# A change to a kernel

A Trainium2 kernel in Tile for eight cores. Each change is traced through the code before it is run; then its result is given, and at the end why.

## The inputs

From the reference program:

~~~python
D_MODEL = 1024
BATCH = 1
SEQ = 2048
DEPTH = 1
GRID_W = 64
CTX_LEN = 256
N_MIXERS = 2
N_A_LAYERS = (DEPTH + N_MIXERS - 1) // N_MIXERS
N_B_LAYERS = DEPTH // N_MIXERS
EPS = 1e-6
HG_EXPAND = 128
HG_HEADS = D_MODEL // HG_EXPAND
HG_DK = HG_EXPAND
HG_DV = D_MODEL // HG_HEADS
HG_F = HG_HEADS * HG_DK
CHUNK = 64
D_RNN = D_MODEL
LRU_BLOCKS = 4
LRU_BW = D_RNN // LRU_BLOCKS
LRU_CONV_W = 4
LRU_C = 8.0
D_FF = 2816
FFN_CONV_W = 3
kernel_name = "hybrid_hgrn2_rglru_convffn_prefix_dit"
_drawn_inputs = setup_float32
def setup_float32(seed: int = 0) -> dict:
    key = jax.random.key(0)
    ks = iter(jax.random.split(key, 32))
    nrm = lambda shape, s: jax.random.normal(next(ks), shape, jnp.float32) * s
    D = D_MODEL
    a0 = jax.random.uniform(next(ks), (N_B_LAYERS, 2, D_RNN), jnp.float32, 0.9, 0.999)
    sig = a0 ** (1.0 / LRU_C)
    lam = jnp.log(sig) - jnp.log1p(-sig)
    return {
        "x": nrm((BATCH, SEQ, D), 1.0),
        "c": nrm((BATCH, D), 1.0),
        "ctx": nrm((BATCH, CTX_LEN, D), 1.0),
        "c_ctx": nrm((D,), 1.0),
        "w_ada": nrm((DEPTH, D, 6 * D), D ** -0.5),
        "b_ada": nrm((DEPTH, 6 * D), 0.02),
        "norm_g": 1.0 + nrm((DEPTH, 2, D), 0.02),
        "hg_w_in": nrm((N_A_LAYERS, D, 5 * D), D ** -0.5),
        "hg_lb_logits": nrm((N_A_LAYERS + 1, 2, HG_F), 0.1),
        "hg_gnorm": 1.0 + nrm((N_A_LAYERS, HG_DV), 0.02),
        "hg_w_out": nrm((N_A_LAYERS, D, D), D ** -0.5),
        "lru_w_in": nrm((N_B_LAYERS, D, 2 * D_RNN), D ** -0.5),
        "lru_conv_w": nrm((N_B_LAYERS, LRU_CONV_W, D_RNN), LRU_CONV_W ** -0.5),
        "lru_conv_b": nrm((N_B_LAYERS, D_RNN), 0.02),
        "lru_wa": nrm((N_B_LAYERS, 2, LRU_BLOCKS, LRU_BW, LRU_BW), LRU_BW ** -0.5),
        "lru_ba": nrm((N_B_LAYERS, 2, D_RNN), 0.02),
        "lru_wx": nrm((N_B_LAYERS, 2, LRU_BLOCKS, LRU_BW, LRU_BW), LRU_BW ** -0.5),
        "lru_bx": nrm((N_B_LAYERS, 2, D_RNN), 0.02),
        "lru_lambda": lam,
        "lru_w_out": nrm((N_B_LAYERS, D_RNN, D), D_RNN ** -0.5),
        "ffn_w_up": nrm((DEPTH, D, 2 * D_FF), D ** -0.5),
        "ffn_conv_w": nrm((DEPTH, FFN_CONV_W, 2 * D_FF), FFN_CONV_W ** -0.5),
        "ffn_conv_b": nrm((DEPTH, 2 * D_FF), 0.02),
        "ffn_w_down": nrm((DEPTH, D_FF, D), D_FF ** -0.5),
        "final_g": 1.0 + nrm((D,), 0.02),
    }
def setup_float32(seed=0):
    import zlib
    import numpy as np
    out = dict(_drawn_inputs(seed))
    spreads = {}
    factors = {'ctx': 8.0,
     'c_ctx': 6.804,
     'norm_g': 3.368,
     'hg_lb_logits': 8.0,
     'hg_gnorm': 4.748,
     'ffn_conv_b': 5.261,
     'final_g': 2.82}
    for name, (base, spread) in spreads.items():
        noise = np.random.default_rng([zlib.crc32(name.encode()), seed]).standard_normal(out[name].shape)
        drawn = base * np.exp(spread * noise) if base else spread * noise
        out[name] = __import__('jax').numpy.asarray(drawn.astype(out[name].dtype))
    for name, factor in factors.items():
        out[name] = (out[name] * factor).astype(out[name].dtype)
    return out
def setup_inputs():
    return {k: jnp.asarray(v).astype(jnp.bfloat16) for k, v in setup_float32(0).items()}
~~~

## The kernel

This version passes the check below. Parts that the changes do not touch are left out, as marked.

~~~python
import numpy as np
from contextlib import ExitStack
from concourse import mybir
import concourse.bass as bass
from concourse.libnrt import PhysicalAddress, get_dma_mask_from_physical
from concourse.replica_groups import logical_to_physical_core_id
from concourse.masks import make_identity
AF = mybir.ActivationFunctionType
ALU = mybir.AluOpType
F32 = mybir.dt.float32
BF = mybir.dt.bfloat16
U16 = mybir.dt.uint16
D = 1024
KT = 8
NB = 4
C = 64
FF = 2816
NF = 22
EPS = 1e-6
GROUPS = [list(range(8))]
O_WOUT = 0
O_Q0 = 16384
O_OSRC = 40960
O_XT = 49280
O_HB = 53440
O_HC = 78016
O_WIN = 90304
O_Q1 = 53440
O_Q2 = 78016
O_ST = 100544
O_Q3 = 100544
O_WDN = 121024
O_TMP = 159424
O_WADA = 188448
O_H2 = 166080
O_AV = 170240
O_LAT = 40960
O_CT = 189760
FG = [(0, 6), (6, 6), (12, 5), (17, 5)]
BO = (0, -1, 1, 2, 3)
LNEXP = "natural_log_exp_and_others"
def input_shard_spec():
    return {}
def kernel(tc, ins, outs):
# ... lines 45 to 48 left out
    with es:
        def spool(name, bufs=1, **kw):
            return es.enter_context(tc.sbuf_pool(name=name, bufs=bufs, **kw))
# ... lines 52 to 54 left out
        class Reg:
            def __init__(self, base):
                self.o = base
            def tile(self, shape, dt, name):
                n = 1
                for q in shape[1:]:
                    n *= q
                n *= 2 if dt in (BF, U16) else 4
                n = (n + 31) // 32 * 32
                t = mp.tile(shape, dt, name=name, offset=self.o, bufs=1, tag=name)
                self.o += n
                return t
        class Rot:
            def __init__(self, base, specs, bufs=2):
                self.m, self.nb = {}, {}
                for nm, nb, *bf in specs:
                    self.m[nm] = (base, nb)
                    self.nb[nm] = bf[0] if bf else bufs
                    base += nb * self.nb[nm]
                self.end = base
            def tile(self, shape, dt, name, tag=None):
                o, nb = self.m[tag or name]
                return mp.tile(shape, dt, name=name, offset=o, bufs=self.nb[tag or name],
                               tag="rot_" + (tag or name))
        ident = cst.tile([128, 128], BF, name="ident")
        make_identity(nc, ident[:])
        ones = cst.tile([128, 128], BF, name="ones")
        pool.memset(ones[:], 1.0)
        epst = cst.tile([128, 1], F32, name="epst")
        pool.memset(epst[:], EPS)
        half = cst.tile([128, 1], F32, name="half")
        pool.memset(half[:], -0.5)
        DDPOOL = True
# ... lines 88 to 92 left out
        xt = ep.tile([128, 2, D], BF, name="xt")
# ... lines 94 to 97 left out
        vc = cst.tile([16, 128], BF, name="vc")
        act.dma_start(out=vc[0:8, :], in_=ins["c"].rearrange("o (k p) -> (o k) p", p=128))
        act.dma_start(out=vc[8:16, :], in_=ins["c_ctx"].rearrange("(k p) -> k p", p=128))
        wada = epw.tile([128, KT, 256], BF, name="wada")
        wadb = epw.tile([128, KT, 512], BF, name="wadb")
        wada_v = ins["w_ada"][0].rearrange("(k p) n -> p k n", p=128)
        act.dma_start(out=wada[:], in_=wada_v[:, :, bass.ds(apid * 256, 256)])
        ct = ep.tile([32, D], BF, name="ct")
        sp.dma_start(out=ct[:], in_=ins["ctx"][0].rearrange("(r t) d -> r t d", r=8)[bass.ds(pid, 1), :, :]
                     .rearrange("o t d -> (o t) d"))
        win = wr.tile([128, KT, 5, 128], BF, name="win")
        win_v = ins["hg_w_in"][0].rearrange("(k p) (s h n) -> s p k h n", p=128, s=5, h=8)
        def load_win(s):
            return sp.dma_start(out=win[:, :, s, :],
                                in_=win_v[s][:, :, bass.ds(pid, 1), :].rearrange("p k o n -> p k (o n)"))
        load_win(1)
        load_win(2)
        v1 = cst.tile([80, 128], BF, name="v1")
# ... lines 116 to 123 left out
        def after(dmas, inst):
            for d_ in dmas:
                tc.add_manual_dep(d_.ins, inst.ins.name,
                                  mybir.DependencyInfo(mybir.DependencyClass.Sync, mybir.DependencyReason.DATA),
                                  reason="order of the loads")
        act.preload_act_table_set(LNEXP)
        cps = pp.tile([128, 16], BF, name="cps", tag="tp", bufs=1)
        pe.transpose(cps[:], vc[:], ident[0:16, 0:16])
        cf = cst.tile([128, 16], F32, name="cf")
        dve.tensor_copy(out=cf[:], in_=cps[:])
        ce = cst.tile([128, 16], F32, name="ce")
# ... lines 135 to 137 left out
        csil = cst.tile([128, 16], BF, name="csil")
        dve.tensor_tensor(out=csil[:], in0=cf[:], in1=ce[:], op=ALU.mult)
        cs_v = csil[:].rearrange("p (s k) -> p k s", s=2)
        sq = ep.tile([128, D], BF, name="sq")
        sq2 = ep.tile([128, D], BF, name="sq2")
        ss = cst.tile([128, 3], F32, name="ss")
        rs = cst.tile([128, 3], F32, name="rs")
        xs = ep.tile([128, 2, D], BF, name="xs")
        cs = ep.tile([32, D], BF, name="cs")
        hs = ep.tile([128, NB, KT, C], BF, name="hs")
        hcs = ep.tile([128, KT, 32], BF, name="hcs")
        def norm_col(i, n):
            act.activation(out=rs[0:n, i:i + 1], in_=ss[0:n, i:i + 1], func=AF.Ln, scale=1.0 / D, bias=epst[0:n, :])
            act.activation(out=rs[0:n, i:i + 1], in_=rs[0:n, i:i + 1], func=AF.Exp, scale=-0.5)
        for i in range(2):
# ... lines 153 to 159 left out
            t = pp.tile([128, KT, 128], BF, name=f"xps{i}", tag="xp", bufs=1)
# ... lines 161 to 168 left out
        cxps = pp.tile([128, KT, 32], BF, name="cxps", tag="xp", bufs=1)
# ... lines 170 to 172 left out
        vps = pp.tile([128, 80], BF, name="vps", tag="tp", bufs=1)
        pe.transpose(vps[:, 0:69], v1[0:69, :], ident[0:69, 0:69])
        vec = cst.tile([128, 80], F32, name="vec")
        dve.tensor_copy(out=vec[:, 0:69], in_=vps[:, 0:69])
        gainv = vec[:, 68:69]
        msend = cst.tile([128, 6, 2], F32, name="msend")
        mrec1 = cst.tile([128, 8, 2, 2], F32, name="mrec1")
        mrec2 = cst.tile([128, 8, 4, 2], F32, name="mrec2")
        mps = pp.tile([128, 6, 2], F32, name="mps", tag="pj", bufs=4)
# ... lines 182 to 191 left out
        hb = [hp.tile([128, KT, 8, C], BF, name=f"hb{j}") for j in range(3)]
        hc = hp.tile([128, KT, 8, 32], BF, name="hc")
        hb.append(hp.tile([128, KT, 8, C], BF, name="hb3"))
# ... lines 195 to 202 left out
        shb = cst.tile([128, 2, KT], BF, name="shb")
        a1 = cst.tile([128, 2, KT], F32, name="a1")
# ... lines 205 to 209 left out
        after([load_win(s) for s in (0, 4)], a1i)
        after([sp.dma_start(out=wadb[:], in_=wada_v[:, :, bass.ds(pid * 512 + 2048, 512)])], a1i)
        xl = eq.tile([128, 2, D], BF, name="xl")
        sp.dma_start(out=xl[:], in_=ins["x"][0].rearrange("(r i p) d -> r p i d", r=8, p=128)[bass.ds(pid, 1)]
                     .rearrange("o p i d -> p (o i) d"))
        xh = eq.tile([2, D], BF, name="xh")
# ... lines 216 to 221 left out
        hm = cst.tile([128, 2], F32, name="hm")
        after([sp.dma_start(out=hm[:], in_=hmd[bass.ds(pid, 1), :, :].rearrange("o p t -> p (o t)"))], a1i)
        cw = cst.tile([88, 2, 128], BF, name="cw")
        cwv = ins["ffn_conv_w"][0].rearrange("t (m p) -> t m p", p=128)
        after([sp.dma_start(out=cw[0:44, 0, :], in_=cwv[0])], a1i)
        after([sp.dma_start(out=cw[44:88, 0, :], in_=cwv[1])], a1i)
        after([sp.dma_start(out=cw[0:44, 1, :], in_=cwv[2])], a1i)
        after([sp.dma_start(out=cw[44:88, 1, :], in_=ins["ffn_conv_b"][0].rearrange("(m p) -> m p", p=128))], a1i)
        fgb = cst.tile([128, D], BF, name="fgb")
        after([sp.dma_start(out=fgb[:], in_=ins["final_g"][:].partition_broadcast(128))], a1i)
        wout = Reg(O_WOUT).tile([128, KT, D], BF, name="wout")
        wout_v = ins["hg_w_out"][0].rearrange("(k p) n -> p k n", p=128)
        wup_v = ins["ffn_w_up"][0].rearrange("(k p) (s n) -> p s k n", p=128, s=2)
        wupq = [Reg(o).tile([128, 2, KT, n * 128], BF, name=f"wup{i}") for i, (o, (f0, n)) in
                enumerate(zip((O_Q0, O_Q1, O_Q2, O_Q3), FG))]
        wdn = Reg(O_WDN).tile([128, NF, D], BF, name="wdn")
        wdn_v = ins["ffn_w_down"][0].rearrange("(k p) n -> p k n", p=128)
        def load_up(i):
            f0, n = FG[i]
            r = []
            for s_ in range(2):
                for k in range(0, KT, 4):
                    r.append(sp.dma_start(out=wupq[i][:, s_, k:k + 4, :], in_=wup_v[:, s_, k:k + 4, f0 * 128:(f0 + n) * 128]))
            return r
        lm = cst.tile([128, 8], F32, name="lm")
# ... lines 247 to 251 left out
        lb = cst.tile([128, 2], F32, name="lb")
        omlb = cst.tile([128, 2], F32, name="omlb")
        nomlb = cst.tile([128, 2], F32, name="nomlb")
# ... lines 255 to 259 left out
        scm = Reg(O_OSRC + 6144).tile([128, 512], BF, name="scm")
# ... lines 261 to 263 left out
        for d in range(2):
            mt = cst.tile([128, 4, 128], BF, name=f"msk{d}")
# ... lines 266 to 284 left out
        E0 = cst.tile([128, 2, 36], F32, name="E0")
        E1T = cst.tile([128, 2, 36], F32, name="E1T")
        GAM = cst.tile([128, 2, 36], F32, name="GAM")
        vt = [st.tile([128, 2, 128], BF, name="vc_t")] + [st.tile([128, 4, 128], BF, name=f"vt{j}") for j in range(NB)]
        E1 = [[None] * NB for _ in range(2)]
        sbf = st.tile([128, 2, 32, 128], BF, name="sbf")
        sT = [[st.tile([128, 4, 128], BF, name=f"sT{d}{i}") for i in range(2)] for d in range(2)]
        kel = [kelr.tile([128, 512], BF, name=f"kel{d}") for d in range(2)]
# ... lines 293 to 297 left out
        g1 = cst.tile([128, KT], F32, name="g1")
        sh2 = cst.tile([128, KT], F32, name="sh2")
        a2 = cst.tile([128, KT], F32, name="a2")
        g2 = cst.tile([128, KT], F32, name="g2")
        cwt = cst.tile([128, 4, 44], F32, name="cwt")
        xT = Reg(O_XT).tile([128, KT, 258], BF, name="xT")
        g2d = Reg(O_WADA + 4096).tile([128, KT, 128], BF, name="g2d")
        g2b = cst.tile([128, D], BF, name="g2b")
        LT = {}
        def qg_mm():
            bps2 = LT["b"] = pp.tile([128, 8], F32, name="bps2", tag="xp", bufs=1)
            for s, col in ((0, 0), (4, 4)):
                for k in range(KT):
                    pe.matmul(bps2[:, col:col + 1], lhsT=win[:, k, s, :], rhs=shb[:, 0, k:k + 1],
                              start=(k == 0), stop=(k == KT - 1))
        def qg_scale():
            for s, col in ((0, 0), (4, 4)):
                dve.tensor_copy(out=biv[:, col:col + 1], in_=LT["b"][:, col:col + 1])
                for k in range(KT):
                    dve.tensor_scalar(out=win[:, k, s, :], in0=win[:, k, s, :], scalar1=a1[:, 0, k:k + 1], scalar2=None,
                                      op0=ALU.mult)
        def mods_late():
            mps2 = LT["m"] = pp.tile([128, 6, 2], F32, name="mps2", tag="xp", bufs=1)
            for m in range(2, 6):
                for k in range(KT):
                    pe.matmul(mps2[:, m, :], lhsT=wadb[:, k, (m - 2) * 128:(m - 1) * 128], rhs=cs_v[:, k, :],
                              start=(k == 0), stop=(k == KT - 1))
        def mods_send():
            dve.tensor_copy(out=msend[:, 2:6, :], in_=LT["m"][:, 2:6, :])
            with tc.collective(replica_groups=GROUPS, shared_outs=[mrec2[:]], sems=1, stream="m") as cc:
                inc = cc.remote_dma_broadcast_einops(mrec2[:], msend[:, 2:6, :], remote_sem=cc.sems[0],
                                                     repeat="R P M F -> S P R M F")
                cc.wait_inc(cc.sems[0], inc, acquire=[mrec2[:]])
        def g2_vec():
            m2 = mrec2[:].rearrange("p r m s -> p (r m) s")
            dve.tensor_tensor(out=g1[:], in0=m2[:, 0:8, 0], in1=vec[:, 32:40], op=ALU.add)
            dve.tensor_tensor(out=sh2[:], in0=m2[:, 8:16, 0], in1=vec[:, 40:48], op=ALU.add)
            dve.tensor_tensor(out=a2[:], in0=m2[:, 16:24, 0], in1=vec[:, 48:56], op=ALU.add)
            dve.scalar_tensor_tensor(out=a2[:], in0=a2[:], scalar=1.0, in1=vec[:, 8:16], op0=ALU.add, op1=ALU.mult)
            dve.tensor_tensor(out=g2[:], in0=m2[:, 24:32, 0], in1=vec[:, 56:64], op=ALU.add)
            for k in range(KT):
                dve.tensor_scalar(out=g2d[:, k, :], in0=ident[:], scalar1=g2[:, k:k + 1], scalar2=None, op0=ALU.mult)
        def g2_mm(hh):
            t = LT["g", hh] = pp.tile([128, 512], F32, name="g2p", tag="xp", bufs=1)
            pe.matmul(t[:], lhsT=ones[:], rhs=g2d[:, 4 * hh:4 * hh + 4, :], start=True, stop=True)
        def g2_cp(hh):
            dve.tensor_copy(out=g2b[:, hh * 512:hh * 512 + 512], in_=LT["g", hh][:])
        def x_t(i):
            t = LT["x", i] = pp.tile([128, KT, 128], BF, name="xtp", tag="xp", bufs=1)
            for k in range(KT):
                pe.transpose(t[:, k, :], xl[:, i, k * 128:(k + 1) * 128], ident[:])
        def x_tc(i):
            dve.tensor_copy(out=xT[:, :, 1 + 128 * i:129 + 128 * i], in_=LT["x", i][:])
        def x_halo():
            t = LT["h"] = pp.tile([128, KT, 2], BF, name="xtp2", tag="tp", bufs=1)
            for k in range(KT):
                pe.transpose(t[:, k, :], xh[:, k * 128:(k + 1) * 128], ident[0:2, 0:2])
        def x_halo_c():
            dve.tensor_copy(out=xT[:, :, 0:258:257], in_=LT["h"][:])
        def conv_vec(i):
            t = LT["c", i] = pp.tile([128, 88], BF, name="cwp", tag="tp", bufs=1)
            pe.transpose(t[:], cw[:, i, :], ident[0:88, 0:88])
        def conv_vec_c(i):
            dve.tensor_copy(out=cwt[:, 2 * i:2 * i + 2, :].rearrange("p a m -> p (a m)"), in_=LT["c", i][:])
# ... lines 362 to 364 left out
        bps = pp.tile([128, 8], F32, name="bps", tag="pj", bufs=4)
        biv = cst.tile([128, 8], F32, name="biv")
        def bias_col(s, which, col):
            for k in range(KT):
                pe.matmul(bps[:, col:col + 1], lhsT=win[:, k, s, :], rhs=shb[:, which, k:k + 1],
                          start=(k == 0), stop=(k == KT - 1))
        wc = Reg(O_OSRC).tile([128, KT, 3, 128], BF, name="wc")
# ... lines 372 to 389 left out
        after([sp.dma_start(out=wout[:, k:k + 4, :], in_=wout_v[:, k:k + 4, :]) for k in (0, 4)], a1i)
# ... lines 391 to 393 left out
        GRP = ((0, -1), (1, 2), (3,))
        NPH = 2 * len(GRP) + 2
# ... lines 396 to 399 left out
            def __init__(self, eng, cost, fn, deps=(), acq=None, rel=(), ph=None, ready=0.0, bias=0.0):
                self.eng, self.cost, self.fn, self.deps = eng, cost, fn, [d_ for d_ in deps if d_ is not None]
                self.acq, self.rel, self.ph, self.ready, self.bias = acq, list(rel), ph, ready, bias
                self.readers = 0
                for o in self.rel:
                    o.readers += 1
                self.end = None
                ops.append(self)
        BOL = [(b, d) for b in BO for d in range(2)]
        ARR = {0: 26.0, -1: 27.6, 1: 30.6, 2: 33.6, 3: 36.5}
        T = {}
        M, SGO, KKO, LNO, SCO, DDO, E0O, E2O, EEO, KEO, TPO, KTO, KPO = ({} for _ in range(13))
        VO, VCO, UO, GMO = {}, {}, {}, {}
        SB_O = {}
        def w_of(b, d):
            return (lambda k: wc[:, k, d, :]) if b < 0 else (lambda k: win[:, k, 1 + d, :])
        def dims(b):
            n = 256 if b < 0 else 512
            return n, n // C
        def mm512(key, name, w, h, n=512):
            ps = pp.tile([128, 512], F32, name=name, tag="pj", bufs=4)
            for k in range(KT):
                pe.matmul(ps[:, 0:n], lhsT=w(k), rhs=h[:, k, :, :], start=(k == 0), stop=(k == KT - 1))
            T[key] = ps
        def f_m(b, d):
            mm512(("z", b, d), "zps", w_of(b, d), hc if b < 0 else hb[b], dims(b)[0])
        def f_s(b, d):
            n = dims(b)[0]
            sg = T["sg", b, d] = tmp.tile([128, 512], F32, name="sg")
            bc = (5 if b < 0 else 1) + d
            act.activation(out=sg[:, 0:n], in_=T["z", b, d][:, 0:n], func=AF.Sigmoid, bias=biv[:, bc:bc + 1])
        def f_kk(b, d):
            n = dims(b)[0]
            kk = T["kk", b, d] = kkr.tile([128, 512], BF, name="kk")
            pool.tensor_scalar(out=kk[:, 0:n], in0=T["sg", b, d][:, 0:n], scalar1=nomlb[:, d:d + 1],
                               scalar2=omlb[:, d:d + 1], op0=ALU.mult, op1=ALU.add)
        def f_ln(b, d):
            n = dims(b)[0]
            sg = T["sg", b, d]
            act.activation(out=sg[:, 0:n], in_=sg[:, 0:n], func=AF.Ln, scale=omlb[:, d:d + 1], bias=lb[:, d:d + 1])
        def f_scan(b, d):
            n = dims(b)[0]
            lf = T["sg", b, d]
            bb = T["bb", b, d] = tmp.tile([128, 512], F32, name="bb")
            r = slice(None, None, 1 if d == 0 else -1)
            dve.tensor_tensor_scan(out=bb[:, 0:n][:, r], data0=scm[:, 0:n], data1=lf[:, 0:n][:, r], initial=0.0,
                                   op0=ALU.mult, op1=ALU.add)
        def views(b, d):
            n, nch = dims(b)
            ref, last = (C // 2, C - 1) if d == 0 else (C - 1 - C // 2, 0)
            return (T["bb", b, d][:, 0:n].rearrange("p (c t) -> p c t", t=C),
                    T["sg", b, d][:, 0:n].rearrange("p (c t) -> p c t", t=C), ref, last, nch)
        def f_dd(b, d):
            b3, d3, ref, last, nch = views(b, d)
            pool.tensor_tensor(out=d3, in0=b3, in1=b3[:, :, ref:ref + 1].to_broadcast([128, nch, C]), op=ALU.subtract)
        def f_e0(b, d):
            b3, d3, ref, last, nch = views(b, d)
            act.activation(out=E0[:, d, pos(b, d):pos(b, d) + nch], in_=b3[:, :, ref], func=AF.Exp)
        def f_e2(b, d):
            b3, d3, ref, last, nch = views(b, d)
            n = dims(b)[0]
            e2 = T["e2", b, d] = tmp.tile([128, 512], BF, name="e2")
            act.activation(out=e2[:, 0:n], in_=T["sg", b, d][:, 0:n], func=AF.Exp, scale=-1.0)
            act.activation(out=E1T[:, d, pos(b, d):pos(b, d) + nch], in_=d3[:, :, last], func=AF.Exp)
        def f_ee(b, d):
            ee = E1[d][b] = st.tile([128, 512], BF, name=f"qe_{d}_{b}")
            act.activation(out=ee[:], in_=T["sg", b, d][:], func=AF.Exp)
        def f_ke(b, d):
            n = dims(b)[0]
            ke = st.tile([128, 512], BF, name=f"ke_{d}_{b}") if b >= 0 else tmp.tile([128, 256], BF, name="kec")
            dve.tensor_tensor(out=ke[:, 0:n], in0=T["kk", b, d][:, 0:n], in1=T["e2", b, d][:, 0:n], op=ALU.mult)
            T["ke", b, d] = ke
        def f_tp(b, d):
            tp = T["tp", b, d] = pp.tile([128, 4, 128], BF, name="tp", tag="tp", bufs=1)
            for i in range(dims(b)[0] // 128):
                pe.transpose(tp[:, i, :], T["ke", b, d][:, i * 128:(i + 1) * 128], ident[:])
        def f_kt(b, d, eng):
            n4 = dims(b)[0] // 128
            if d == 0:
                kt = mp.tile([128, 4, 128], BF, name=f"kt_{d}_{b}", tag="ktf", bufs=3, offset=ktf)
            else:
                kt = st.tile([128, n4, 128], BF, name=f"kt_{d}_{b}")
            (dve.tensor_copy if eng == "DVE" else act.copy)(out=kt[:, 0:n4, :], in_=T["tp", b, d][:, 0:n4, :])
            T["kt", b, d] = kt
        def f_v(b):
            mm512(("v", b), "vps2", (lambda k: wc[:, k, 2, :]) if b < 0 else (lambda k: win[:, k, 3, :]),
                  hc if b < 0 else hb[b], dims(b)[0])
        def f_vc(b):
            n = dims(b)[0]
            vb = T["vb", b] = tmp.tile([128, 512], BF, name="vb")
            act.activation(out=vb[:, 0:n], in_=T["v", b][:, 0:n], func=AF.Identity, bias=biv[:, 7 if b < 0 else 3:8 if b < 0 else 4])
        def f_vp(b):
            tp = T["vp", b] = pp.tile([128, 4, 128], BF, name="tpv", tag="tp", bufs=1)
            for i in range(dims(b)[0] // 128):
                pe.transpose(tp[:, i, :], T["vb", b][:, i * 128:(i + 1) * 128], ident[:])
        def f_vt(b, eng):
            n4 = dims(b)[0] // 128
            (dve.tensor_copy if eng == "DVE" else act.copy)(out=vt[b + 1][:, 0:n4, :], in_=T["vp", b][:, 0:n4, :])
        def f_u(b, d, h):
            if "ue" not in T:
                T["ue"] = pp.tile([128, 2, 2, 128], F32, name="ue", tag="ue")
                T["uo"] = pp.tile([128, 2, 2, 128], F32, name="uo", tag="uo")
            kt, v_ = T["kt", b, d], vt[b + 1]
            for i in range(2):
                for e in range(2):
                    sl = slice(64 * e, 64 * e + 64)
                    pe.matmul(T["ue" if e == 0 else "uo"][:, d, i, :], lhsT=kt[sl, 2 * h + i, :], rhs=v_[sl, 2 * h + i, :],
                              start=True, stop=True)
        def f_gam(b, d):
            lo, hi = pos(b, d), pos(b, d) + dims(b)[1]
            step = -1 if d == 0 else 1
            if b < 0:
                lo, hi = (lo + 1, hi) if d == 0 else (lo, hi - 1)
            dve.tensor_tensor(out=GAM[:, d, lo:hi], in0=E0[:, d, lo:hi], in1=E1T[:, d, lo + step:hi + step], op=ALU.mult)
        def f_sbf(b, d, c, eng, prev):
            p = pos(b, d) + c
            step = -1 if d == 0 else 1
            o, i = sbf[:, d, b * 8 + c, :], T["S", prev][:]
            if eng == "Pool":
                pool.tensor_scalar(out=o, in0=i, scalar1=E1T[:, d, p + step:p + step + 1], scalar2=E0[:, d, p:p + 1],
                                   op0=ALU.mult, op1=ALU.mult)
            elif eng == "ACT":
                act.mul(out=o, in_=i, mul=GAM[:, d, p:p + 1])
            else:
                dve.tensor_scalar(out=o, in0=i, scalar1=GAM[:, d, p:p + 1], scalar2=None, op0=ALU.mult)
        def f_st(b, d, c, prev, key):
            u = T["ue" if c % 2 == 0 else "uo"][:, d, c // 2 % 2, :]
            s2 = T["S", key] = mp.tile([128, 128], F32, name="S", tag=f"S{d}", bufs=5, offset=O_ST + 2560 * d)
            if prev is None:
                dve.tensor_copy(out=s2[:], in_=u)
            else:
                p = pos(b, d) + c
                dve.scalar_tensor_tensor(out=s2[:], in0=T["S", prev][:], scalar=GAM[:, d, p:p + 1], in1=u,
                                         op0=ALU.mult, op1=ALU.add)
        def f_q(b):
            mm512(("q", b), "qps", lambda k: win[:, k, 0, :], hb[b])
        def f_qs(b):
            sg = T["qs", b] = tmp.tile([128, 512], BF, name="sgq", tag="sg")
            act.activation(out=sg[:], in_=T["q", b][:], func=AF.Sigmoid, bias=biv[:, 0:1])
        def f_qq(b):
            q_ = T["q_", b] = tmp.tile([128, 512], BF, name="q_")
            dve.scalar_tensor_tensor(out=q_[:], in0=T["q", b][:], scalar=biv[:, 0:1], in1=T["qs", b][:], op0=ALU.add,
                                     op1=ALU.mult)
        def f_qe(b, d):
            dve.tensor_tensor(out=E1[d][b][:], in0=E1[d][b][:], in1=T["q_", b][:], op=ALU.mult)
        def f_g(b):
            mm512(("g", b), "gps", lambda k: win[:, k, 4, :], hb[b])
        def f_gs(b):
            sg = T["gs", b] = tmp.tile([128, 512], BF, name="sgg", tag="sg")
            act.activation(out=sg[:], in_=T["g", b][:], func=AF.Sigmoid, bias=biv[:, 4:5])
        def f_gg(b):
            g_ = T["gg", b] = st.tile([128, 512], BF, name=f"g_{b}")
            dve.scalar_tensor_tensor(out=g_[:], in0=T["g", b][:], scalar=biv[:, 4:5], in1=T["gs", b][:], op0=ALU.add,
                                     op1=ALU.mult)
        c3 = lambda t_: t_[:].rearrange("p (c t) -> p c t", t=C)
        def f_kel(b, d):
            ea = 0 if d == 0 else 32
            pool.tensor_copy(out=c3(kel[d])[:, :, ea:ea + 32], in_=c3(T["ke", b, d])[:, :, ea:ea + 32])
        def f_sc(b, d):
            sc = T["sc", b, d] = pp.tile([128, 4, 128], F32, name="sc", tag="pj", bufs=4)
            ea, la = (0, 32) if d == 0 else (32, 0)
            ke = T["ke", b, d]
            for i in range(4):
                o3 = sc[:, i, :].rearrange("p (c t) -> p c t", t=C)
                q3 = c3(E1[d][b])[:, 2 * i:2 * i + 2, :]
                pe.matmul(o3[:, :, ea:ea + 32], lhsT=kel[d][:, i * 128:(i + 1) * 128], rhs=q3[:, :, ea:ea + 32],
                          start=True, stop=True)
                pe.matmul(o3[:, :, la:la + 32], lhsT=ke[:, i * 128:(i + 1) * 128], rhs=q3[:, :, la:la + 32],
                          start=True, stop=True)
        def f_mk(b, d, it):
            dve.copy_predicated(out=sT[d][it % 2][:], mask=msk[d][:].bitcast(U16), data=T["sc", b, d][:])
        def f_o(b, it):
            op = T["o", b] = pp.tile([128, 512], F32, name="op", tag="pj", bufs=4)
            for i in range(4):
                sl = op[:, i * 128:(i + 1) * 128]
                pe.matmul(sl, lhsT=vt[b + 1][:, i, :], rhs=sT[0][it % 2][:, i, :], start=True, stop=False)
                pe.matmul(sl, lhsT=vt[b + 1][:, i, :], rhs=sT[1][it % 2][:, i, :], start=False, stop=False)
                for c in (2 * i, 2 * i + 1):
                    for d in range(2):
                        pe.matmul(op[:, c * C:(c + 1) * C], lhsT=sbf[:, d, b * 8 + c, :],
                                  rhs=E1[d][b][:, c * C:(c + 1) * C], start=False, stop=(c % 2 == 1 and d == 1))
        def f_sq(b):
            sq_ = T["osq", b] = tmp.tile([128, 512], BF, name="osq", tag="q_")
            act.activation(out=sq_[:], in_=T["o", b][:], func=AF.Square)
        def f_ms(b):
            m_ = T["ms", b] = pp.tile([128, 512], F32, name="ms", tag="xp", bufs=1)
            pe.matmul(m_[:], lhsT=ones[:], rhs=T["osq", b][:], start=True, stop=True)
        def f_rl(b):
            rr = T["rr", b] = tmp.tile([128, 512], F32, name="orr", tag="bb")
            act.activation(out=rr[:], in_=T["ms", b][:], func=AF.Ln, scale=1.0 / 128, bias=epst[:])
        def f_re(b):
            rb = T["rb", b] = tmp.tile([128, 512], BF, name="orb", tag="e2")
            act.activation(out=rb[:], in_=T["rr", b][:], func=AF.Exp, scale=-0.5)
        def f_gr(b):
            gr = T["gr", b] = kkr.tile([128, 512], BF, name="ogr", tag="kk")
            dve.tensor_tensor(out=gr[:], in0=T["gg", b][:], in1=T["rb", b][:], op=ALU.mult)
        def f_os(b):
            if "osrc" not in T:
                osrc = T["osrc"] = osr.tile([128, 8, 258], BF, name="osrc")
                pool.memset(osrc[:, 0, 0:1], 0.0)
                pool.memset(osrc[:, 7, 257:258], 0.0)
            osrc = T["osrc"]
            dve.scalar_tensor_tensor(out=osrc[:, 2 * b:2 * b + 2, 1:257], in0=T["o", b][:].rearrange("p (s t) -> p s t", s=2),
                                     scalar=gainv, in1=T["gr", b][:].rearrange("p (s t) -> p s t", s=2), op0=ALU.mult,
                                     op1=ALU.mult)
# ... lines 605 to 654 left out
        LU = [None, None]
        SBF_O = {(b, d): [] for b in range(NB) for d in range(2)}
# ... lines 657 to 660 left out
        QO, QE, GO, GG = {}, {}, {}, {}
# ... lines 662 to 672 left out
        SCR, MK, OO, FIN = {}, {}, {}, {}
# ... lines 674 to 680 left out
                           + list(QE.values()), acq="pj")
            sq_ = Op("ACT", .48, P_(f_sq, b), [o], acq="q_", ph=NPH - 1)
            ms_ = Op("PE", .27, P_(f_ms, b), [sq_], acq="xp", rel=[sq_])
            rl = Op("ACT", .57, P_(f_rl, b), [ms_], acq="bb", rel=[ms_], ph=NPH - 1)
            re = Op("ACT", .52, P_(f_re, b), [rl], acq="e2", rel=[rl], ph=NPH - 1)
            gr = Op("DVE", .34, P_(f_gr, b), [re, GG[b]], acq="kk", rel=[re])
            FIN[b] = Op("DVE", .66, P_(f_os, b), [gr], rel=[gr, o])
        mo = Op("PE", .8, mods_late, acq="xp", bias=100, ready=48.0)
        mod = Op("DVE", .1, mods_send, [mo], rel=[mo], bias=100)
        mod = Op("CC", 7.0, lambda: None, [mod])
        xo = None
        for i in range(2):
            xo = Op("PE", .9, P_(x_t, i), [mo, xo], acq="xp", ready=47.0, bias=-200)
            xo = Op("DVE", .6, P_(x_tc, i), [xo], rel=[xo], bias=-200)
        xo = Op("PE", .3, x_halo, [mo, xo], acq="tp", ready=47.0, bias=-200)
        xo = Op("DVE", .1, x_halo_c, [xo], rel=[xo], bias=-200)
        for i in range(2):
            xo = Op("PE", .1, P_(conv_vec, i), [mo, xo], acq="tp", ready=47.0, bias=-200)
            xo = Op("DVE", .2, P_(conv_vec_c, i), [xo], rel=[xo], bias=-200)
        go = Op("DVE", 1.7, g2_vec, [mod], bias=-300)
        for i in range(2):
            gp = Op("PE", .25, P_(g2_mm, i), [go], acq="xp", bias=-300)
            go = Op("DVE", .6, P_(g2_cp, i), [gp], rel=[gp], bias=-300)
        succ = {o: [] for o in ops}
        for o in ops:
            o.deps = list(dict.fromkeys(o.deps))
            for d_ in o.deps:
                succ[d_].append(o)
        cmin = lambda o: min(o.cost) if isinstance(o.cost, tuple) else o.cost
        for o in reversed(ops):
            o.pri = 0.0
        def rank(o, memo={}):
            if id(o) not in memo:
                memo[id(o)] = cmin(o) + .12 + max([rank(x) for x in succ[o]], default=0.0)
            return memo[id(o)]
        for o in ops:
            o.pri = rank(o) + o.bias
        now, phase = 25.0, 0
        free = {"PE": 25.0, "ACT": 25.0, "DVE": 25.0, "Pool": 25.0, "CC": 0.0, "CC2": 0.0}
        todo = list(ops)
        releases = []
        nph = [sum(1 for o in ops if o.ph == i) for i in range(NPH)]
        LAT = .12
        while todo:
            for r in [r for r in releases if r[0] <= now + 1e-9]:
                res[r[1]] += 1
                releases.remove(r)
            did = False
            cand = [o for o in todo if o.ready <= now + 1e-9 and all(d_.end is not None and d_.end + LAT <= now + 1e-9
                                                                     for d_ in o.deps)]
            cand.sort(key=lambda o: -o.pri)
            for o in cand:
                engs = o.eng if isinstance(o.eng, tuple) else (o.eng,)
                costs = o.cost if isinstance(o.cost, tuple) else (o.cost,)
                for e_, c_ in zip(engs, costs):
                    if free[e_] > now + 1e-9 or (o.acq and res[o.acq] == 0):
                        continue
                    if o.ph is not None and o.ph != phase:
                        continue
                    if len(engs) > 1:
                        o.fn(eng=e_)
                    else:
                        o.fn()
                    if o.acq:
                        res[o.acq] -= 1
                    o.end = free[e_] = now + c_
                    for r in o.rel:
                        r.readers -= 1
                        r.lastend = max(getattr(r, "lastend", 0.0), o.end)
                        if r.readers == 0 and r.acq:
                            releases.append((r.lastend + LAT, r.acq))
                    todo.remove(o)
                    did = True
                    if o.ph is not None:
                        nph[o.ph] -= 1
                        if nph[o.ph] == 0 and phase < NPH - 1:
                            phase += 1
                            if phase % 2 == 1:
                                act.preload_act_table_set(LNEXP)
                            free["ACT"] += 1.3
                    break
            if not did:
                nxt = [f for f in free.values() if f > now + 1e-9] + [r[0] for r in releases if r[0] > now + 1e-9]
                nxt += [o.ready for o in todo if o.ready > now + 1e-9]
                nxt += [o.end + LAT for o in ops if o.end is not None and o.end + LAT > now + 1e-9]
                assert nxt, (res, phase, [(o.eng, o.fn.func.__name__, o.fn.args) for o in todo[:30] if hasattr(o.fn, 'func')])
                now = min(nxt)
        wt = pp.tile([128, 512], F32, name="warm0", tag="xp", bufs=1)
        for _ in range(12):
            pe.matmul(wt[:], lhsT=ones[:], rhs=sbf[:, 0, 0:4, :], start=True, stop=True)
        ms.close()
        osrc = T["osrc"]
        dve.tensor_copy(out=osrc[:, 0:7, 257], in_=osrc[:, 1:8, 1])
        dve.tensor_copy(out=osrc[:, 1:8, 0], in_=osrc[:, 0:7, 256])
        oT = osr.tile([128, 8, 258], BF, name="oT")
        with tc.collective(replica_groups=GROUPS, shared_outs=[oT[:]], sems=1) as cc:
            inc = cc.remote_dma_broadcast_einops(oT[:], osrc[:], remote_sem=cc.sems[0], rearrange="R P S F -> S P R F")
            a2a = cc.last_trigger
            cc.wait_inc(cc.sems[0], inc, acquire=[oT[:]])
        load_up(1)
        for i in (2, 3):
            after(load_up(i), a2a)
        wdl = []
        for k in range(0, NF, 4):
            n_ = min(4, NF - k)
            wdl.append(sp.dma_start(out=wdn[:, k:k + n_, :], in_=wdn_v[:, k:k + n_, :]))
        after(wdl, a2a)
        ps_es.close()
        ps_es2 = ExitStack()
        pq = ps_es2.enter_context(tc.psum_pool(name="pq", bufs=1))
        avr = Reg(O_AV)
        ctr = Reg(O_CT)
        latT = avr.tile([128, KT, 258], F32, name="latT")
        sqt = ctr.tile([128, KT, 258], BF, name="sqt")
        r2 = ctr.tile([128, 258], F32, name="r2")
        h2 = Reg(O_H2).tile([128, KT, 258], BF, name="h2")
        identf = cst.tile([128, 128], F32, name="identf")
        dve.tensor_copy(out=identf[:], in_=ident[:])
        lat = Reg(O_LAT).tile([128, 2, D], F32, name="lat")
        av = Reg(O_AV + 8256).tile([128, NF, 256], BF, name="av")
        ft = Rot(O_CT, [("t10", 1024), ("t11", 1024), ("t20", 1024), ("t21", 1024), ("t30", 512), ("t31", 512), ("sl", 512)])
        allr = [Reg(o).tile([128, 2, 8, 512], BF, name=f"allr{i}") for i, o in enumerate((O_Q0, O_Q1))]
        UP = {}
        def warm(n_):
            t = pq.tile([128, 512], F32, name="warm", tag="dp", bufs=2)
            for _ in range(n_):
                pe.matmul(t[:], lhsT=ones[:], rhs=wout[:, 0, 0:512], start=True, stop=True)
        def up_new(f, s):
            UP[f, s] = pq.tile([128, 258], F32, name="up", tag="up", bufs=5)
        def up_mm(f, s, k):
            gi = max(i for i in range(4) if FG[i][0] <= f)
            fl = f - FG[gi][0]
            pe.matmul(UP[f, s][:], lhsT=wupq[gi][:, s, k, fl * 128:(fl + 1) * 128], rhs=h2[:, k, :],
                      start=(k == 0), stop=(k == KT - 1))
        def conv(f):
            uu = []
            for s in range(2):
                m = s * NF + f
                up = UP[f, s]
                t1 = ft.tile([128, 256], F32, name="t1", tag=f"t1{s}")
                act.activation(out=t1[:], in_=up[:, 1:257], func=AF.Identity, scale=cwt[:, 1, m:m + 1], bias=cwt[:, 3, m:m + 1])
                t2 = ft.tile([128, 256], F32, name="t2", tag=f"t2{s}")
                dve.scalar_tensor_tensor(out=t2[:], in0=up[:, 0:256], scalar=cwt[:, 0, m:m + 1], in1=t1[:], op0=ALU.mult, op1=ALU.add)
                t3 = ft.tile([128, 256], BF, name="t3", tag=f"t3{s}")
                dve.scalar_tensor_tensor(out=t3[:], in0=up[:, 2:258], scalar=cwt[:, 2, m:m + 1], in1=t2[:], op0=ALU.mult, op1=ALU.add)
                uu.append(t3)
            sl = ft.tile([128, 256], BF, name="sl")
            act.activation(out=sl[:], in_=uu[0][:], func=AF.Silu)
            pool.tensor_tensor(out=av[:, f, :], in0=sl[:], in1=uu[1][:], op=ALU.mult)
        with tc.manual_schedule(engines={mybir.EngineType.PE, mybir.EngineType.Activation, mybir.EngineType.DVE}):
            msp = pq.tile([128, 258], F32, name="msp", tag="mi")
            def ms_mm(m):
                pe.matmul(msp[:], lhsT=ones[:], rhs=sqt[:, m, :], start=(m == 0), stop=(m == KT - 1))
            for m in range(KT):
                yp = pq.tile([128, 258], F32, name="yp", tag="up", bufs=5)
                for k in range(8):
                    pe.matmul(yp[:], lhsT=wout[:, k, m * 128:(m + 1) * 128], rhs=oT[:, k, :], start=(k == 0), stop=(k == 7))
                dve.scalar_tensor_tensor(out=latT[:, m, :], in0=yp[:], scalar=g1[:, m:m + 1], in1=xT[:, m, :],
                                         op0=ALU.mult, op1=ALU.add)
                act.activation(out=sqt[:, m, :], in_=latT[:, m, :], func=AF.Square)
                if m >= 2:
                    ms_mm(m - 2)
            ms_mm(KT - 2)
            ms_mm(KT - 1)
            act.activation(out=r2[:], in_=msp[:], func=AF.Ln, scale=1.0 / D, bias=epst[:])
            act.activation(out=r2[:], in_=r2[:], func=AF.Exp, scale=-0.5)
            warm(8)
            for f in range(2):
                for s in range(2):
                    up_new(f, s)
            for m in range(KT):
                hx = mp.tile([128, 258], F32, name="hx", offset=O_CT + 6144, bufs=2)
                dve.scalar_tensor_tensor(out=hx[:], in0=latT[:, m, :], scalar=a2[:, m:m + 1], in1=r2[:],
                                         op0=ALU.mult, op1=ALU.mult)
                act.activation(out=h2[:, m, :], in_=hx[:], func=AF.Identity, bias=sh2[:, m:m + 1])
                pool.tensor_tensor(out=h2[:, m, 0:258:257], in0=h2[:, m, 0:258:257], in1=hm[:], op=ALU.mult)
                for f in range(2):
                    for s in range(2):
                        up_mm(f, s, m)
            conv(0)
            conv(1)
        PIECES = ((0, 64, 2), (64, 64, 2), (128, 64, 2), (192, 32, 4), (224, 32, 4))
        latv = lat[:].rearrange("p i d -> p (i d)")
        LC = []
        def lat_at(x):
            t0, n, h = PIECES[x]
            return latv[:, t0 * 8:t0 * 8 + D // h]
        def lat_tr(i, hh):
            t = pq.tile([128, 4, 128], F32, name="ltp", tag="mi")
            for k in range(4):
                pe.transpose(t[:, k, :], latT[:, hh * 4 + k, 1 + i * 128:129 + i * 128], identf[:])
            t2 = t[:].rearrange("p k n -> p (k n)")
            for x, (t0, n, h) in enumerate(PIECES):
                if t0 // 128 == i:
                    w = D // h
                    for y in range(h // 2):
                        g_ = hh * h // 2 + y
                        LC.append((lat_at(x)[g_ * n:g_ * n + n, :], t2[t0 % 128:t0 % 128 + n, y * w:y * w + w]))
        l2r = Reg(O_WOUT)
        cs_ = {}
        LTF = (4, 6, 8, 12)
        ms2 = es.enter_context(ExitStack())
        ms2.enter_context(tc.manual_schedule(engines={mybir.EngineType.PE, mybir.EngineType.Pool}))
        for f in range(2, NF):
            for s in range(2):
                up_new(f, s)
                for k in range(KT):
                    up_mm(f, s, k)
            conv(f)
            for i, f0 in ((0, 7), (1, 13)):
                if f0 <= f < f0 + 4:
                    pool.memset(allr[i][:, (f - f0) // 2, (f - f0) % 2 * 4:(f - f0) % 2 * 4 + 4, :].bitcast(F32), 0.0)
            if f == 16:
                for h in (2, 4):
                    n, w = 128 // h, D // h
                    g2h = l2r.tile([128, w], BF, name=f"g2h{h}")
                    fgh = l2r.tile([128, w], BF, name=f"fgh{h}")
                    same = l2r.tile([128, 128], F32, name=f"same{h}")
                    for y in range(h):
                        hp = slice(y * n, y * n + n)
                        pool.tensor_copy(out=g2h[hp, :], in_=g2b[hp, y * w:y * w + w])
                        pool.tensor_copy(out=fgh[hp, :], in_=fgb[hp, y * w:y * w + w])
                        pool.tensor_tensor(out=same[:, hp], in0=identf[:, 0:n], in1=identf[:, n:2 * n], op=ALU.add)
                        for z in range(2, h):
                            pool.tensor_tensor(out=same[:, hp], in0=same[:, hp], in1=identf[:, z * n:z * n + n], op=ALU.add)
                    cs_[h] = g2h, fgh, same
            if f in LTF and not LC:
                lat_tr(LTF.index(f) // 2, LTF.index(f) % 2)
            for _ in range(2):
                if LC:
                    o_, i_ = LC.pop(0)
                    act.activation(out=o_, in_=i_, func=AF.Copy)
        ms2.close()
        def to_rank0(x, res):
            dst = allp(x)[:, 1:8]
            with tc.collective(replica_groups=GROUPS, shared_outs=[dst], sems=1, stream=f"o{x}") as cc:
                for arm in tc.SwitchCoreId([mybir.EngineType.Pool]):
                    r = arm.logical % 8
                    phys = [logical_to_physical_core_id(arm.logical - r + x, arm.node_id_4) for x in range(8)]
                    masks = [get_dma_mask_from_physical(p_, phys[0]) for p_ in phys]
                    home = PhysicalAddress.from_phys(phys[0])
                    if r > 0:
                        cc.remote_dma(dst[:, r - 1, :], res, remote_sem=cc.sems[0], pid=home.pnc, routing_id=home.rid,
                                      dma_engine_mask=masks[r])
                    else:
                        cc.wait_entry_barrier(synchronizes=[])
                        cc.wait_inc(cc.sems[0], sum(bin(m_).count("1") for m_ in masks[1:]), acquire=[dst])
        def allp(x):
            t0, n, h = PIECES[x]
            v = allr[t0 // 128][:, t0 % 128 // 64]
            if n < 64:
                v = v.rearrange("p r c -> p (r c)").rearrange("p (x r c) -> p x r c", x=64 // n, r=8)[:, t0 % 64 // n]
            return v
        junk = l2r.tile([128, 512], BF, name="junk")
        l2o = l2r.o
        l2r.o += 4096
        def finish_piece(x, fs, l2):
            t0, n, h = PIECES[x]
            g2h, fgh, same = cs_[h]
            fp = pq.tile([128, 1], F32, name="fp", tag="mi")
            pe.matmul(fp[:], lhsT=same[:], rhs=fs[:, 0:1], start=True, stop=True)
            dve.tensor_scalar(out=fs[:, 0:1], in0=fp[:], scalar1=1.0 / D, scalar2=EPS, op0=ALU.mult, op1=ALU.add)
            pool.tensor_tensor(out=fs[:, 0:1], in0=fs[:, 0:1], in1=half[:], op=ALU.pow)
            res = allp(x)[:, 0, :]
            dve.scalar_tensor_tensor(out=res, in0=l2, scalar=fs[:, 0:1], in1=fgh[:], op0=ALU.mult, op1=ALU.mult)
            to_rank0(x, res)
            ov = out[0].rearrange("(r u) (h c) -> h u r c", r=8, h=h)
            for y in range(h):
                sp.dma_start(out=ov[y][t0:t0 + n], in_=allp(x)[y * n:y * n + n])
        prev = None
        for x, (t0, n, h) in enumerate(PIECES):
            g2h, fgh, same = cs_[h]
            w = D // h
            fs = l2r.tile([128, 2], F32, name=f"fs{x}")
            l2 = mp.tile([128, 512], F32, name="l2", offset=l2o, bufs=2)[:, 0:w]
            dp = pq.tile([128, 512], F32, name="dp", tag="dp", bufs=2)
            for f in range(NF):
                for y in range(h):
                    pe.matmul(dp[y * n:y * n + n, 0:w], lhsT=av[:, f, t0:t0 + n], rhs=wdn[:, f, y * w:y * w + w],
                              start=(f == 0), stop=(f == NF - 1), tile_position=(0, y * n))
                if f == (13 if h == 2 else 17) and prev:
                    finish_piece(*prev)
            dve.tensor_tensor(out=l2, in0=dp[:, 0:w], in1=g2h[:], op=ALU.mult)
            dve.tensor_tensor(out=l2, in0=l2, in1=lat_at(x), op=ALU.add)
            act.activation(out=junk[:, 0:w], in_=l2, func=AF.Square, accum_out=fs[:, 0:1])
            prev = (x, fs, l2)
        finish_piece(*prev)
        ps_es2.close()
~~~

## The check

Each version is built for the chip and then run in the instruction-level simulator with its race detector on. The run must end, and the outputs must be finite and agree with the reference within bounds. A version can fail by a data race, a semaphore race, a deadlock, NaN or inf, wrong values, a read of memory that it has not written, or a refusal by the build. The simulator fills memory that was never written with NaN and refuses most reads of bytes that still belong to an earlier tile. Tile gives a tile its slot at its first write; tiles of one tag take their slots in the order in which the code first writes them, while other ready work may be reordered; a deadlock over slots is found when the kernel is built.

## Change 1, to the kernel above

~~~diff
--- before.py
+++ after.py
@@ -878,7 +878,7 @@
                         LC.append((lat_at(x)[g_ * n:g_ * n + n, :], t2[t0 % 128:t0 % 128 + n, y * w:y * w + w]))
         l2r = Reg(O_WOUT)
         cs_ = {}
-        LTF = (4, 6, 8, 12)
+        LTF = (4, 4, 6, 9)
         ms2 = es.enter_context(ExitStack())
         ms2.enter_context(tc.manual_schedule(engines={mybir.EngineType.PE, mybir.EngineType.Pool}))
         for f in range(2, NF):
@@ -890,8 +890,8 @@
             for i, f0 in ((0, 7), (1, 13)):
                 if f0 <= f < f0 + 4:
                     pool.memset(allr[i][:, (f - f0) // 2, (f - f0) % 2 * 4:(f - f0) % 2 * 4 + 4, :].bitcast(F32), 0.0)
-            if f == 16:
-                for h in (2, 4):
+            if f in (11, 12):
+                for h in ((2,) if f == 11 else (4,)):
                     n, w = 128 // h, D // h
                     g2h = l2r.tile([128, w], BF, name=f"g2h{h}")
                     fgh = l2r.tile([128, w], BF, name=f"fgh{h}")
~~~

### Trace

**Step 1. The diff.**
- Hunk 1: `LTF = (4, 6, 8, 12)` becomes `(4, 4, 6, 9)`. It sets when `lat_tr(i, hh)` runs and with which arguments. Touched: PSUM tag `mi` (`ltp`), list `LC`, tile `lat` at O_LAT, source `latT`.
- Hunk 2: the block building `g2h`, `fgh` and `same` moves from f == 16 to f = 11 for h = 2 and f = 12 for h = 4. Touched: `l2r` at O_WOUT, Pool queue, dictionary `cs_`.

**Step 2. Hunk 1, the trips by hand.** The deciding lines are `if f in LTF and not LC:` and `lat_tr(LTF.index(f) // 2, LTF.index(f) % 2)`. Before the change:
- f = 4 has index 0, giving (0,0); f = 6 has index 1, giving (0,1).
- f = 8 has index 2, giving (1,0); f = 12 has index 3, giving (1,1).

All four quarters are called.

After the change, each f of `range(2, NF)` is visited once and `index` returns the first match.
- f = 4: index 0, giving (0,0).
- f = 6: index 2, giving (1,0).
- f = 9: index 3, giving (1,1).

Position 1 can never be returned, so `lat_tr(0, 1)` is not called on any trip.

**Step 3. Could `not LC` drop a further call?** `lat_tr(0,0)` appends for pieces 0 and 1 (h = 2, one y each): 2 entries, both popped at f = 4. At f = 6 the list is empty. `lat_tr(1,0)` appends 1 + 2 + 2 = 5 entries, popped 2 at f = 6, 2 at f = 7 and 1 at f = 8. At f = 9 it is empty again, and 5 more go at f = 9, 10 and 11. Nothing else is lost.

**Step 4. Which bytes does the missing call leave?** For h = 2, `g_ = hh * h // 2 + y`, so hh = 0 gives g_ = 0 and hh = 1 gives g_ = 1. The target is `lat_at(x)[g_ * n:g_ * n + n, :]` with n = 64. The hh = 0 call writes partitions 0 to 63. The hh = 1 call would have written partitions 64 to 127.
- `lat_at(0)` is columns 0:512 and `lat_at(1)` is columns 512:1024.
- Partitions 64 to 127 of those 1024 columns therefore have no writer under `lat`. `lat_at(2)` starts at column 1024, so the i = 1 calls do not reach them.

**Step 5. Are they read?** In the last loop, x = 0 has h = 2 and w = 512. `dve.tensor_tensor(out=l2, in0=l2, in1=lat_at(x), op=ALU.add)` reads all 128 partitions of columns 0:512. That includes 64 to 127, never written under this tile. x = 1 repeats it on columns 512:1024. No other printed line writes `lat` in between.

What lies underneath: `lat` starts at 40960, and the missing bytes are 40960 to 45056 per partition. `wc` was placed at O_OSRC = 40960 with 8·3·128·2 = 6144 bytes, covering them on all 128 partitions. The placement of `osr` is left out. So the bytes held another tile's data, and the simulator refuses such a read; whatever occupied them, nobody wrote them as `lat`.

**Step 6. PSUM tag `mi` with earlier transposes.** Does `ltp` at f = 6 wait for something behind it? The single slot holds the f = 4 tile, whose two readers are the ACT copies issued at f = 4. Those need only the f = 4 transposes and earlier work. The f = 9 tile waits on copies issued by f = 8. No cycle arises here.

**Step 7. Hunk 2.** Are the O_WOUT bytes free at f = 11? The printed readers of `wout` are the `yp` matmuls and `warm(8)`, both ahead of the f loop on PE, and Tile orders overwriters against tracked readers. The h = 2 set takes 1024 + 1024 + 512 bytes and the h = 4 set 512 + 512 + 512, in the same order as before, so every offset is unchanged. `identf` and `fgb` are written earlier; `g2b` comes from `g2_cp`, long before. All operands are SBUF, legal for Pool. The `allr` memsets run at f = 7 to 10 and 13 to 16, in other regions. `cs_[2]` and `cs_[4]` both exist before `finish_piece`. The moved Pool work follows `conv(11)` and `conv(12)` and waits on nothing later, so this hunk closes clean.

**Step 8. Weighing.** The only fault is the unreachable second 4 in `LTF`. It is certain on every schedule, since the omission is fixed while the program is generated. It is met first at the `lat_at(0)` add of piece 0, before any output can be compared. Finite wrong values or NaN would follow only if the read were let through. The forecast is a read of memory this tile never wrote, still holding another tile's data.

Verdict before the run: it reads memory that it has not written, or goes out of bounds (chance of passing: 2 in 100).

### Result

The version read memory that it had not written, or went out of bounds.

~~~text
concourse.bass_interp.WorkerFailure: Worker process crashed during simulation: 1 (exit code 1), 2 (exit code 1), 3 (exit code 1), 4 (exit code 1), 5 (exit code 1), 6 (exit code 1), 7 (exit code 1), 8 (exit code 1)
Worker 1 raised RuntimeError: Attempt to read data for sbuf tensor lat_1646 (id: 264) accessed memory that's potentially conflicting with
- osrc_1534 (line 64, id: 250)
(The other workers' errors are in this exception's `raised`, and on stderr.)
~~~

## Trying a fix

Steps 2, 4 and 5 found it: the second 4 in `LTF` is unreachable, leaving `lat_1646` unwritten where the message finds `osrc_1534`, likely placed at `O_OSRC`, which equals `O_LAT`. A repair needs four distinct trips, each meeting an empty `LC`; 5 is the earliest for `lat_tr(0, 1)`.

~~~diff
--- before.py
+++ after.py
@@ -879,5 +879,5 @@
         l2r = Reg(O_WOUT)
         cs_ = {}
-        LTF = (4, 4, 6, 9)
+        LTF = (4, 5, 6, 9)
         ms2 = es.enter_context(ExitStack())
         ms2.enter_context(tc.manual_schedule(engines={mybir.EngineType.PE, mybir.EngineType.Pool}))
~~~

Trips 4, 5, 6 and 9 now give all four quarters. Each of the first two queues 2 copies and pops both on its own trip; the third queues 5, popped by trip 8, so `LC` is empty every time. The `ltp` of trip 5 waits only for copies issued on trip 4, so the single `mi` slot should not deadlock. The moved Pool block's operands and offsets look sound. Chance of passing: 93 in 100.

The patched version passed the check.

The run confirms that the entries 4, 5, 6 and 9 cure the fault; the patched version was not run on a chip. The call `lat_tr(0, 1)` now runs at f = 5, not at 4, but still before the former 6, and the rest of the change is kept. "5 is the earliest" holds only while the first entry is 4 and the entries ascend, since the loop starts at 2. The placement of `osrc` was a guess at a left-out line.

## Why change 1 failed

The rule is Python's: `index` on a tuple returns the first match, so a repeated entry hides the later position. Before the change the four entries of `LTF` differed, which kept each quarter reachable.

A chip would be harmed too (not run): the add would take `osrc` leftovers as F32, and the `same` matmul would carry them into the norm of tokens 0 to 127 of the core.

The trace in hindsight. Step 2 decided it, and Steps 4 and 5 carried it to the read.

Step 5 set `wc` under the missing bytes and noted that the placement of `osr` is left out; the message names `osrc` as the earlier tile in conflict with the read of `lat`.

Step 7's clean finding on the moved `g2h`, `fgh` and `same` block agrees with the patched version, which keeps that block at f = 11 and 12 and passed. Step 6's finding of no cycle on tag `mi` agrees with the failing version reaching simulation.

To carry over. When a schedule table is looked up by value with `index`, check after retiming that its entries stay distinct and that each position is still produced. Then check that every slice the later full-tile read covers still has a writer.
